# A change to a kernel

A Trainium2 kernel in raw Bass. Each change is traced through the code before it is run; then its result is given, and at the end why.

## The inputs

From the reference program:

~~~python
D_MODEL = 1024
BATCH = 1
SEQ = 1024
DEPTH = 1
D_MIX = D_MODEL
POOL_WIDTH = D_MIX // 4
POOL_WINDOWS = (2, 4, 8, 16)
N_POOL_GROUPS = len(POOL_WINDOWS)
POOL_GROUP_DIM = POOL_WIDTH // N_POOL_GROUPS
SSD_WIDTH = D_MIX - POOL_WIDTH
SSD_HEAD_DIM = 64
SSD_HEADS = SSD_WIDTH // SSD_HEAD_DIM
SSD_GROUPS = 4
SSD_HEADS_PER_GROUP = SSD_HEADS // SSD_GROUPS
SSD_STATE = 128
SSD_CONV = 4
SSD_CHUNK = 128
SSD_CONV_DIM = SSD_WIDTH + 2 * SSD_GROUPS * SSD_STATE
IN_PROJ_DIM = POOL_WIDTH + SSD_WIDTH + SSD_CONV_DIM + SSD_HEADS
N_EXPERT_GROUPS = 4
EXPERTS_PER_GROUP = 8
N_EXPERTS = N_EXPERT_GROUPS * EXPERTS_PER_GROUP
TOP_K = 2
EXPERT_FF = 512
MOE_BLOCK = 128
NORM_EPS = 1e-6
N_MIXERS = 4
HEAD_DIM = 64
N_Q_HEADS = D_MODEL // HEAD_DIM
N_KV_HEADS = 4
GQA_GROUP = N_Q_HEADS // N_KV_HEADS
ATTN_Q_DIM = N_Q_HEADS * HEAD_DIM
ATTN_KV_DIM = N_KV_HEADS * HEAD_DIM
ATTN_IN_DIM = ATTN_Q_DIM + 2 * ATTN_KV_DIM
SWA_WINDOW = 128
SWA_BLOCK = 128
MOBA_BLOCK = 256
def setup_inputs(seed=0):
    out = dict(first_inputs(seed))
    for name, value in second_inputs(seed + 1).items():
        if name != "x":
            out[name + "_2"] = value
    return out
def setup_inputs(seed=0):
    import zlib
    import numpy as np
    out = dict(_drawn_inputs(seed))
    spreads = {}
    factors = {'b_group': 6.06,
     'b_router': 4.984,
     'norm_mix_2': 5.799,
     'norm_ffn_2': 4.076,
     'swa_sinks_2': 31.464}
    for name, (base, spread) in spreads.items():
        noise = np.random.default_rng([zlib.crc32(name.encode()), seed]).standard_normal(out[name].shape)
        drawn = base * np.exp(spread * noise) if base else spread * noise
        out[name] = __import__('jax').numpy.asarray(drawn.astype(out[name].dtype))
    for name, factor in factors.items():
        out[name] = (out[name] * factor).astype(out[name].dtype)
    return out
~~~

## The kernel

This version passes the check below. Parts that the changes do not touch are left out, as marked.

~~~python
from contextlib import ExitStack, contextmanager
import concourse.bass as bass
from concourse import mybir
import numpy as np
ALU = mybir.AluOpType
ACT = mybir.ActivationFunctionType
AX = mybir.AxisListType
F32 = mybir.dt.float32
F32R = mybir.dt.float32r
I32 = mybir.dt.int32
P = 128
T = 1024
D = 1024
KT = D // P
NT = T // P
HALF = 512
# ... lines 17 to 19 left out
HEADS, HD, GROUPS, STATE = 12, 64, 4, 128
HPG = HEADS // GROUPS
CH = 128
NCH = T // CH
EG, EPG = 4, 8
NE = EG * EPG
FF = 512
TOK = 32
CT = P // TOK
EARLY = 3
NGRP = -(-(2 * T // TOK + NE - 1) // CT)
NTAB = NGRP * CT + CT
UT = KT + FF // P
NPAIR, RING, CODE = UT // 2, 17, 32
RING_AT = 6
IN_MIXER = 10
AHEAD = 6
FW, YW = FF // CT, D // CT
Q_HEADS, KV_HEADS = 16, 4
FFT = 2816 // P
# ... lines 40 to 68 left out
        self.sem = stage.sem("n_" + key)
# ... lines 70 to 110 left out
    def sb(self, name, shape, dt=F32):
        return self.ctx.enter_context(self.nc.sbuf_tensor(f"{self.name}_{name}", shape, dt))
    def ps(self, name, shape, dt=F32):
        return self.ctx.enter_context(self.nc.psum_tensor(f"{self.name}_{name}", shape, dt))
    def sem(self, name):
        self.sems.append(self.ctx.enter_context(self.nc.semaphore(f"{self.name}_{name}")))
        return self.sems[-1]
    def block(self):
        return self.nc.Block()
    def wait(self, eng, lane, name, i=None):
        count, per, trips = self.counts.get((self.name, lane.key, name), (CREDIT + 1, 0, 0))
        if trips and i is None:
            i = trips - 1
        eng.wait_ge(lane.sem, count + per * i if trips and per else count)
# ... lines 125 to 127 left out
        self.sem = {n: st.sem("s_" + n) for names in owner.values() for n in names}
# ... lines 129 to 135 left out
    def wait(self, e, name, step):
        e.wait_ge(self.sem[name], step + (self.lead + 1))
class Gemm:
    def __init__(self, st, kt=KT, psum=True, given=None, name="w"):
        self.st = st
# ... lines 141 to 157 left out
        raw, hi, lo = (x[:, b, 0:kt * P] for x in (self.raw, self.hi, self.lo))
# ... lines 159 to 179 left out
    def mult(self, pe, i, base, b, xh, xl, kt=KT, hs=(0, HALF), before=None, to=None):
# ... lines 181 to 198 left out
    def __init__(self, st, name, per=1):
        self.sem, self.per = st.sem("p_" + name), per
# ... lines 201 to 204 left out
    def wait(self, e, q, n=1):
        i, c = q
        at = self.per * (c + 2) + n
        e.wait_ge(self.sem, at if i is None else 2 * self.per * i + at)
# ... lines 209 to 215 left out
class Kernel:
# ... lines 217 to 227 left out
    def build(self, upto=None):
        nc = self.nc
        with ExitStack() as ctx:
            sb = lambda n, s, d=F32: ctx.enter_context(nc.sbuf_tensor(n, s, d))
# ... lines 232 to 237 left out
            x_at = nc.sbuf_base - 4 * KT * T
            self.s_xout = ctx.enter_context(nc.semaphore("x_out"))
            self.xt_dram = nc.dram_tensor("xt_scratch", (P, KT, T), F32).ap()
            self.acs_dram = nc.dram_tensor("acs_scratch", (NCH, HEADS, CH), F32).ap()
            self.h_dram = nc.dram_tensor("h_scratch", (T, D), F32).ap()
# ... lines 243 to 245 left out
            self.y_dram = nc.dram_tensor("y_scratch", (NGRP * P, D), F32).ap()
            with nc.sbuf_tensor("xh_mix", [P, KT, T], F32R) as self.xh, nc.sbuf_tensor("xl_mix", [P, KT, T], F32R) as self.xl:
                self.mixer_in()
                self.ssd()
                self.s_spill = ctx.enter_context(nc.semaphore("x_spilled"))
                self.weights = self.stage("moew")
# ... lines 252 to 257 stand in the diff
                self.weights.sb("room", [P, FF // P // 2 + RING, 2 * D])
                self.wup = self.places[:, 0:KT // 2, :].rearrange("p a (b d) -> p (a b) d", b=2)
                self.wdown = self.places[:, KT // 2:NPAIR, :].rearrange("p a (b d) -> p (a b) d", b=2)
                self.xg, self.idx = self.weights.sb("xg", [P, D]), self.weights.sb("idx", [P, 1], I32)
                self.s_idx, self.s_g = self.weights.sem("idx"), self.weights.sem("gathered")
                self.gate2 = self.weights.sb("gate2", [P, YW])
# ... lines 264 to 273 left out
    def const(self, name, rows=P):
        at = CONSTS[name]
        if at.start >= NEARLY:
            return self.late[0:rows, at.start - NEARLY:at.stop - NEARLY]
        return self.consts[0:rows, at]
    def rstd(self, st, sq_sum, total, rstd, name="rstd", after=None):
        def pe(e):
            after(e)
            for h in range(0, T, HALF):
                m = e.matmul(total[:, h:h + HALF], self.const("ones"), sq_sum[:, h:h + HALF], start=True, stop=True)
            st.pe(m, name + "_sum")
# ... lines 285 to 289 left out
        def act(e):
            st.wait(e, st.dve, name + "_inv")
            st.act(e.activation(rstd[:, :], rstd[:, :], ACT.Sqrt), name)
# ... lines 293 to 314 left out
        def act(e):
            if shift is not None:
                st.wait(e, st.dve, "mod")
            for k in range(KT):
                st.wait(e, st.dve, f"scaled{k}")
                if shift is None:
                    st.act(e.activation(self.xh[:, k, :], tmp[:, k % 4, :], ACT.Copy), f"hi{k}")
                else:
                    st.act(e.activation(self.xh[:, k, :], tmp[:, k % 4, :], ACT.Identity, bias=shift[:, k:k + 1]), f"hi{k}")
        def pool(e):
            for k in range(1, KT, 2) if shift is None else ():
                lo(e, k)
        return dve, act, pool
    def sum_squares(self, st, sq, acc, ready, each=lambda e, k: None):
        def act(e):
            ready(e)
            for k in range(KT):
                if k >= 2:
                    st.wait(e, st.dve, f"sq_added{k - 2}")
                each(e, k)
                st.act(e.activation(sq[:, k % 2, :], self.x[:, k, :], ACT.Square), f"sq{k}")
# ... lines 336 to 344 left out
    def modulation(self, st, wa, silu_c, s_wa, first, trips, per=3):
# ... lines 346 to 350 left out
        def dve(e, i):
            for k in range(per):
                e.wait_ge(s_wa[k], 16 * i + 16)
                e.scalar_tensor_tensor(wa[k], wa[k], 1.0, silu_c[:, :], ALU.mult, ALU.mult,
                                       accum_out=self.mod[:, bass.ds(per * i + (first + k), 1)]).then_inc(s_ada, 1)
# ... lines 356 to 364 left out
    def mixer_in(self):
# ... lines 366 to 368 left out
        PAD, NB, WA = 16, 4, 5
# ... lines 370 to 373 left out
        order = [t for k in range(KT) for t in (KT + k, k)] + [2 * KT, 2 * KT + 1, 46, 47]
        with self.stage("in") as st:
            g = Gemm(st)
            raw = st.sb("raw", [P, 2, PAD + T])
# ... lines 378 to 405 left out
            with st.block() as blk:
                @blk.sync
                def _(e):
                    def tokens(t):
                        e.dma_start(xtok[:, t, :], ins["x"][t]).then_inc(s_x[t], 16)
                    def ada(n):
                        if n >= WA:
                            e.wait_ge(s_first_ada, n - WA + 1)
                        e.dma_start(first_wa[:, n % WA, :], ins["w_ada"][order[n]]).then_inc(s_first_wa[n % WA], 16)
# ... lines 415 to 462 left out
                def _(e):
# ... lines 464 to 507 left out
                    ident = self.consts[0:HEADS, 0:HEADS]
# ... lines 509 to 638 left out
                def _(e):
# ... lines 640 to 644 left out
                    ones = slice(KT, 2 * KT)
# ... lines 646 to 649 left out
                    def ada(n):
                        e.wait_ge(s_first_wa[n % WA], 16 * (n // WA) + 16)
                        e.scalar_tensor_tensor(first_wa[:, n % WA, :], first_wa[:, n % WA, :], 1.0, silu_c, ALU.mult, ALU.mult,
                                               accum_out=self.mod[:, order[n]:order[n] + 1]).then_inc(s_first_ada, 1)
                    def inverse(q):
                        c = slice(NB * q, NB * q + NB)
                        st.wait(e, st.act, f"sq{NB * q + NB - 1}")
# ... lines 657 to 661 left out
                        st.dve(e.tensor_tensor(diag[q].rearrange("p (t n) -> p t n", n=P), self.const("ident").unsqueeze(1).to_broadcast([P, NB, P]),
                                               root[:, NB * q:NB * q + NB].unsqueeze(2).to_broadcast([P, NB, P]), ALU.mult), f"diag{q}")
# ... lines 664 to 716 left out
                    e.wait_ge(s_first_ada, len(order))
# ... lines 718 to 760 left out
                    for j in range(POOL_T):
# ... lines 762 to 774 left out
                        for half, src in ((0, s), (1, r)):
                            rows = slice(64 * half, 64 * half + 64)
# ... lines 777 to 788 left out
    def ssd(self):
# ... lines 790 to 793 left out
        with self.stage("ssd") as st:
# ... lines 795 to 807 left out
            s_row = [st.sem(f"row{b}") for b in range(3)]
# ... lines 809 to 823 left out
            with st.block() as blk:
                @blk.sync
                def _(e):
                    for c in range(NCH):
                        row = self.acs_dram[c].rearrange("h t -> (h t)").unsqueeze(0).to_broadcast([P, HEADS * CH])
                        if c >= 3:
                            wait(e, "y", c - 3)
                        e.dma_start(ce[c % 3], row).then_inc(s_row[c % 3], 16)
# ... lines 832 to 835 left out
                        if c == 3:
                            e.wait_ge(s_zeros, 1)
                            with e.Fori(2 * T // P, NGRP) as i:
                                e.dma_start(self.y_dram[bass.ds(i * P, P), :].rearrange("p (a d) -> p a d", a=2), zeros.unsqueeze(1).to_broadcast([P, 2, HALF])).then_inc(s_fill, 16)
# ... lines 840 to 844 left out
                def _(e):
                    steps.start(e, "pool")
                    d_skip = self.cols[:, COLS["d_skip"]]
                    e.tensor_tensor(skip[:, :, :], self.const("ident").unsqueeze(1).to_broadcast([P, SSD_T, P]),
                                    d_skip.unsqueeze(2).to_broadcast([P, SSD_T, P]), ALU.mult).then_inc(s_skip, 1)
# ... lines 850 to 908 left out
                def _(e):
                    steps.start(e, "act")
                    e.preload_act_table(ACT.Exp)
                    def exps(c):
                        b, row = c % 2, ce[c % 3]
# ... lines 914 to 991 left out
    def mixer_out(self):
# ... lines 993 to 995 left out
        with self.stage("mixout") as st:
# ... lines 997 to 1010 left out
            with st.block() as blk:
# ... lines 1012 to 1039 left out
                        st.pool(e.tensor_scalar(wide[:, k, :], self.const("ones"), shift[:, k:k + 1], None, ALU.mult), "wide")
# ... lines 1041 to 1045 left out
                def _(e):
# ... lines 1047 to 1055 left out
                    def spread(j):
                        if j:
                            st.wait(e, st.dve, f"normed1{j - 1}")
                        for q in range(2):
                            for h in range(2):
                                rows = slice(64 * h + 32 * q, 64 * h + 32 * q + 32)
# ... lines 1062 to 1160 left out
    def tables(self, sb):
        self.slots = sb("slots", [P, 2 * NT], I32)
        self.gates = sb("gates", [P, 2 * NT])
        self.expert_of = sb("expert_of", [P, NTAB], I32)
        self.copied_at, self.order = sb("copied_at", [P, NE], I32), sb("order", [P, NE], I32)
        self.groups = sb("groups", [P, 1], I32)
        self.rows = sb("rows", [P, NGRP + 2], I32)
        self.w_route, self.b_route = sb("w_route", [P, KT, EG + NE]), sb("b_route", [P, EG + NE])
        self.lg = self.w_route[:, :, :].rearrange("p k r -> p (k r)")
    def route(self):
# ... lines 1171 to 1187 stand in the diff
                if name not in W and n >= P and taken["at"] + n <= FF // P * D:
                    W[name] = spare[:, taken["at"]:taken["at"] + n]
                    taken["at"] += n
                elif name not in W:
                    W[name] = st.sb(name, [P, n])
                a = W[name][:, 0:n]
                if len(shape) == 2:
                    return a.rearrange("p (a b) -> p a b", b=shape[1])
# ... lines 1196 to 1205 stand in the diff
                def _(e):
                    e.dma_start(self.late[:, :], ins["consts"][:, NEARLY:NCONST]).then_inc(s_late, 16)
# ... lines 1208 to 1215 stand in the diff
                            st.wait(e, st.dve, "order")
                            o_reg = e.value_load(self.order[0:1, EARLY:EARLY + 1], min_val=0, max_val=NE - 1)
                        e.wait_ge(self.s_w[p], 16 * o)
                        e.dma_start(self.raw[:, at, :], self.expert_pair(o if o < EARLY else o_reg, p)).then_inc(self.s_w[p], 16)
                    e.wait_ge(self.s_spill, 16 * KT)
# ... lines 1221 to 1228 stand in the diff
                    for t in range(NT):
                        m = e.matmul(small[:, t:t + 1], self.acc_sq[:, t * P:(t + 1) * P], self.const("ones")[:, 0:1], start=True, stop=True)
                    st.pe(m, "sums")
                    def turn(t):
                        if t >= 2:
                            st.wait(e, st.act, f"htok{t - 2}")
                        for k in range(KT):
                            m = e.transpose(turned[t % 2][:, k * P:(k + 1) * P], x[:, k, t * P:(t + 1) * P], self.const("ident"))
                        st.pe(m, f"turned{t}")
                    for t in range(6):
                        turn(t)
                    st.wait(e, st.pool, "diag")
                    for j in range(CT):
# ... lines 1242 to 1251 stand in the diff
                    e.matmul(queue[:, 0:NE], units_p, at_p, start=True, stop=True)
# ... lines 1253 to 1268 stand in the diff
                    e.preload_act_table(ACT.Sqrt)
                    st.wait(e, st.dve, "inv")
                    st.act(e.activation(root[:, :], root[:, :], ACT.Sqrt), "root")
# ... lines 1272 to 1280 stand in the diff
                    st.act(e.activation(g_exp, g_exp, ACT.Exp), "g_exp")
                    st.wait(e, st.dve, "e_arg")
                    st.act(e.activation(e_exp, e_exp, ACT.Exp), "e_exp")
                    e.wait_ge(self.s_spill, 16 * KT)
                    for p in range(NPAIR):
                        if p == KT // 2:
                            st.wait(e, st.pe, "rows")
# ... lines 1288 to 1290 left out
                def _(e):
                    dve = st.dve
                    dve.start(e)
                    def do(ins, name=None):
                        dve(ins, name)
                        dve.settle()
                    def over(a, *shape):
                        return a.to_broadcast([P, *shape])
                    iota8 = self.const("iota8")
                    def first_largest(v, n, onehot, most):
                        eq, low = buf(f"eq{n}", NT, n), buf("low", NT)
                        do(e.tensor_reduce(most, v, AX.X, ALU.max))
                        do(e.tensor_tensor(eq, v, over(most.unsqueeze(2), NT, n), ALU.is_equal))
                        do(e.scalar_tensor_tensor(eq, eq, -64.0, over(iota8[:, 0:n].unsqueeze(1), NT, n), ALU.mult, ALU.add))
                        do(e.tensor_reduce(low, eq, AX.X, ALU.min))
                        do(e.tensor_tensor(onehot, eq, over(low.unsqueeze(2), NT, n), ALU.is_equal))
                    PADS = NE // 2
                    run = [buf(f"run{b}", PADS + NE) for b in range(2)]
                    for b in range(2):
                        do(e.memset(run[b][:, 0:PADS], 0.0))
                    e.wait_ge(s_late, 16)
                    st.wait(e, st.pe, "sums")
                    do(e.tensor_scalar(root[:, :], small[:, 0:NT], 1.0 / D, EPS, ALU.mult, ALU.add))
                    do(e.reciprocal(root[:, :], root[:, :]), "inv")
                    st.wait(e, st.act, "root")
                    do(e.tensor_tensor(lg, lg, over(root[:, :].unsqueeze(2), NT, R), ALU.mult))
                    do(e.tensor_tensor(lg, lg, over(self.b_route[:, :].unsqueeze(1), NT, R), ALU.add))
                    g_one, g_most = buf("g_one", NT, EG), buf("g_most", NT)
                    first_largest(lg[:, :, 0:EG], EG, g_one, g_most)
                    do(e.tensor_tensor(g_exp, lg[:, :, 0:EG], over(g_most.unsqueeze(2), NT, EG), ALU.subtract), "g_arg")
                    el = lg[:, :, EG:].rearrange("p t (g x) -> p t g x", g=EG)
                    prod, within = buf("prod", NT, EG, EPG), buf("within", NT, EPG)
                    g_wide = over(g_one.unsqueeze(3), NT, EG, EPG)
                    do(e.tensor_tensor(prod, el, g_wide, ALU.mult))
                    do(e.tensor_reduce(within, prod.rearrange("p t g x -> p t x g"), AX.X, ALU.add))
                    one, most = [buf(f"one{k}", NT, EPG) for k in range(2)], [buf(f"most{k}", NT) for k in range(2)]
# ... lines 1327 to 1329 left out
                    do(e.tensor_tensor(e_exp, most[1], most[0], ALU.subtract), "e_arg")
                    hot = [buf(f"hot{k}", NT, EG, EPG) for k in range(2)]
                    for k in range(2):
# ... lines 1333 to 1347 stand in the diff
                    do(e.scalar_tensor_tensor(key, cnt, float(NE), self.const("prio"), ALU.mult, ALU.add))
                    do(e.tensor_tensor(cut, key[0:NE, :], ident_p, ALU.mult))
                    do(e.tensor_reduce(own, cut, AX.X, ALU.add))
                    do(e.tensor_scalar(cut, key[0:NE, :], own, None, ALU.is_gt))
                    do(e.tensor_reduce(more, cut, AX.X, ALU.add))
                    do(e.tensor_scalar(at_p, self.const("rank_at", rows=NE), more, None, ALU.is_equal))
                    do(e.tensor_scalar(nb, cnt, 1.0 / TOK, (TOK - 1) / (2.0 * TOK), ALU.mult, ALU.add))
                    do(e.tensor_scalar(nb, nb, ROUND, -ROUND, ALU.add, ALU.add))
                    do(e.tensor_tensor(cut, nb[0:NE, :], ident_p, ALU.mult))
                    do(e.tensor_reduce(units, cut, AX.X, ALU.add))
                    do(e.tensor_scalar(units_p, self.const("ones", rows=NE), units, None, ALU.mult), "at")
                    st.wait(e, st.pe, "queue")
                    do(e.tensor_copy(run[0][:, PADS:], queue[:, 0:NE]))
# ... lines 1361 to 1363 left out
                    end, start = run[1][:, PADS:], buf("start", NE)
                    do(e.tensor_tensor(start, end, queue[:, 0:NE], ALU.subtract))
# ... lines 1366 to 1377 stand in the diff
                    do(e.tensor_scalar(blocks, blocks, ROUND, -ROUND, ALU.add, ALU.add))
                    do(e.scalar_tensor_tensor(in_block, blocks, -float(P), slot, ALU.mult, ALU.add))
# ... lines 1380 to 1391 stand in the diff
                    do(e.tensor_scalar(first, first, 1.0, None, ALU.max))
                    do(e.tensor_copy(self.copied_at[:, :], first))
                    begun, ng = buf("begun", NGRP), buf("ng", 1)
                    do(e.tensor_tensor(begun, over(end[:, NE - 1:NE], NGRP), self.const("group_steps"), ALU.is_gt))
# ... lines 1396 to 1405 stand in the diff
                    do(e.tensor_scalar(turns, turns, ROUND, -ROUND, ALU.add, ALU.add))
                    do(e.tensor_scalar(ring, row, float(NPAIR), float(NPAIR + RING_AT), ALU.mult, ALU.add))
                    do(e.scalar_tensor_tensor(ring, turns, -float(RING), ring, ALU.mult, ALU.add))
                    do(e.tensor_tensor(ring, ring, changed, ALU.mult))
                    do(e.scalar_tensor_tensor(ring, row, float(CODE), ring, ALU.mult, ALU.add))
                    do(e.tensor_copy(self.expert_of[0:1, :], ring))
                    psum_, den = buf("g_sum", NT), buf("den", NT)
                    st.wait(e, st.act, "g_exp")
                    do(e.tensor_reduce(psum_, g_exp, AX.X, ALU.add))
# ... lines 1415 to 1419 left out
    def place(self, o, p):
        return (NPAIR * o + p + RING_AT) % RING
    def expert_pair(self, x, p):
        src, n = (self.ins["w13"], p) if p < KT // 2 else (self.ins["w2"], p - KT // 2)
        return src[x, n] if isinstance(x, int) else src[bass.ds(x, 1), n].rearrange("o p d -> (o p) d")
    def experts(self):
        raw, s_w = self.raw, self.s_w
# ... lines 1427 to 1429 left out
        with self.stage("moe") as st:
            wup, wdown = self.wup, self.wdown
            xg, idx, s_idx, s_g = self.xg, self.idx, self.s_idx, self.s_g
# ... lines 1433 to 1446 left out
            expert = lambda e, v: e.value_load(self.expert_of[0:1, bass.ds(v, 1)], min_val=0, max_val=CODE * NE - 1)
# ... lines 1448 to 1450 left out
            flat = lambda w, t, n: w[:, t:t + n, :].rearrange("p t d -> p (t d)")
            rows = lambda j: slice(TOK * j, TOK * (j + 1))
# ... lines 1453 to 1462 left out
            def copy_down(e, k, v, o):
                t, n = DOWN[k]
                e.wait_ge(s_w[t // 2], o // CODE * 16 + 16)
                e.wait_ge(s_downfree, FF // P * v + (t - KT + n))
# ... lines 1467 to 1498 left out
            with st.block() as blk:
                @blk.sync
                def _(e):
# ... lines 1502 to 1510 left out
                    source = e.value_load(self.order[0:1, EARLY:EARLY + 1], min_val=0, max_val=NE - 1)
                    load(EARLY, NPAIR - 1, 0, copied(1), source)
                    with e.Fori(1, NE - 3) as i:
                        gone = copied(i)
                        source = e.value_load(self.order[0:1, bass.ds(i + 3, 1)], min_val=0, max_val=NE - 1)
# ... lines 1516 to 1530 left out
                def _(e):
                    def gather(g):
                        e.nop(nofuse=True)
                        e.tensor_copy(idx[:, :], self.rows[:, g:g + 1] if isinstance(g, int) else self.rows[:, bass.ds(g, 1)]).then_inc(s_idx, 1)
                        e.wait_ge(s_idx, g + 1)
# ... lines 1536 to 1542 stand in the diff
                    gather(1)
                    e.wait_ge(s_g, 32)
                    e.wait_ge(s_xturn, 2)
                    gather(2)
                    with e.Fori(0, NGRP - 1) as i:
                        with e.If(i + 1 < n):
                            e.wait_ge(s_g, 16 * i + 48)
                            e.wait_ge(s_xturn, i + 3)
                            gather(i + 3)
                    e.wait_ge(s_g, 16 * n + 32)
                @blk.tensor
                def _(e):
                    n = ngroups(e)
                    e.sem_inc(s_upfree, KT)
                    e.sem_inc(s_downfree, FF // P)
                    def turn_x(g):
                        e.wait_ge(s_g, 16 * g + 16)
                        for k in range(KT):
                            m = e.transpose(xturn[:, k * P:(k + 1) * P], xg[:, k * P:(k + 1) * P], self.const("ident"))
# ... lines 1562 to 1642 left out
                def _(e):
# ... lines 1644 to 1649 left out
                    def turn_a(v):
                        e.wait_ge(s_act, v + 1)
                        e.wait_ge(s_downfree, FF // P * v + FF // P)
                        e.nop(nofuse=True)
                        e.transpose(at[:, :], act_[:, :]).then_inc(s_at, 1)
                    def y_out(v, u, g):
                        e.wait_ge(s_downfree, FF // P * v + 2 * (FF // P))
# ... lines 1657 to 1660 left out
                        b = g % 2 if isinstance(g, int) else bass.ds(g % 2, 1)
                        to = ysb[:, b, u, :] if isinstance(g, int) else ysb[:, b, u, :].rearrange("p o c -> p (o c)")
                        e.tensor_tensor(to, yp[u % 2][:, 0:YW], self.gate2[:, :], ALU.mult).then_inc(s_yout, 1)
                    def group(g, unit, first=False):
                        x = {} if first else {-1: expert(e, unit(-1))}
                        for u in range(CT):
# ... lines 1667 to 1671 left out
                            if u == 0:
                                x[1] = expert(e, unit(u + 1))
                            if u >= 2 or not first:
                                y_out(unit(u - 2), (u - 2) % CT, g if u >= 2 else g - 1)
                            def more():
                                if u == 0:
                                    x[0] = expert(e, unit(u))
                                if u < CT - 1:
                                    x[u + 2] = expert(e, unit(u + 2))
                            if u == 0 and not first:
                                copy_x_last(e, g)
# ... lines 1683 to 1691 stand in the diff
                            group(i + 1, lambda u: CT * i + (CT + u))
                    gated(CT * n + (CT - 1), CT - 1)
                    turn_a(CT * n + (CT - 1))
                    copy_down(e, "dve", CT * n + (CT - 1), final)
                    y_out(CT * n + (CT - 2), CT - 2, n)
                    y_out(CT * n + (CT - 1), CT - 1, n)
    def middle(self):
# ... lines 1699 to 1701 left out
        HT = NT // 2
# ... lines 1703 to 1707 left out
        with self.stage("mid") as st:
            g = Gemm(st, psum=False)
            g.acc = [st.ps(f"acc{b}", [P, HALF]) for b in range(2)]
            later = [st.sb(f"y{k}", [P, 2, D]) for k in range(2)]
            ys = lambda k, n: self.qkv[:, QKV - 2 * HT + 2 * n + k, :] if n < HT else later[k][:, n % 2, :]
            rows = [self.acc_sq[:, :].rearrange("p (r t) -> p r t", r=2), st.sb("rows1", [P, 2, HALF])]
            weigh = self.w_route[:, :, 0:TOK]
            squared = [sq[:, 0, :], sq[:, 1, :], rows[1][:, :, :].rearrange("p r t -> p (r t)"), self.acc_sq[:, :]]
            squared += [*squared[0:3], ys(0, NT - 1)]
            small, root, fold = st.sb("small", [P, 2, 2 * HT]), st.sb("root", [P, 2, 2 * HT]), st.sb("fold", [P, KT])
# ... lines 1718 to 1721 left out
            s_g = [st.sem(f"g{n}") for n in range(NT)]
# ... lines 1723 to 1726 left out
            with st.block() as blk:
# ... lines 1728 to 1739 left out
                def _(e):
                    def gather(n):
                        if n >= HT + 2:
                            st.wait(e, st.pe, f"turned{n - 2}")
                        for k in range(2):
                            at = n + NT * k
                            e.indirect_dma_start(out=ys(k, n), out_offset=None, in_=self.y_dram,
                                                 in_offset=bass.IndirectOffsetOnAxis(ap=self.slots[:, at:at + 1], axis=0)).then_inc(s_g[n], 16)
# ... lines 1748 to 1824 left out
                def _(e):
                    st.act.start(e)
                    e.preload_act_table(ACT.Sqrt)
                    def scale(n):
                        e.wait_ge(s_g[n], 32)
# ... lines 1830 to 1845 left out
                    def row(h, r):
# ... lines 1847 to 1871 left out
                def _(e):
# ... lines 1873 to 1893 left out
                    def squares(h):
# ... lines 1895 to 1899 left out
                        both = chunks(diag[:, 0, :])[:, :, 0::TOK // 2].rearrange("p c r -> p r c")
# ... lines 1901 to 1918 left out
                            st.dve(e.tensor_scalar(diag[:, t, :], self.const("ident"), root[:, h, at:at + 1], None, ALU.mult), f"diag{h}{r}")
                    def evict(h, j):
                        g.ready(e, j // 2, QKV * h, j % 2)
                        if j == 0:
                            st.wait(e, st.act, f"rows{h}1")
                        g.empty(e.tensor_tensor(self.qkv[:, j, half(h)], g.acc[j % 2][:, :], rows[h][:, 1, :], ALU.mult))
                    def renorm(h, k):
                        if k == 0:
                            st.wait(e, st.act, f"rows{h}0")
# ... lines 1928 to 1964 left out
    def attention(self):
# ... lines 1966 to 1968 left out
        with self.stage("att") as st:
# ... lines 1970 to 1973 left out
            small = lambda name: st.sb(name, [P, KV_HEADS, G4])
# ... lines 1975 to 1995 left out
            def both(u):
                return [(j, 4 * (u // 2) + j) for j in (2 * (u % 2), 2 * (u % 2) + 1)]
            with st.block() as blk:
# ... lines 1999 to 2077 left out
                def _(e):
# ... lines 2079 to 2089 left out
                    def even(u):
                        wait(e, "turned", both(u)[0][1])
# ... lines 2092 to 2112 left out
                def _(e):
# ... lines 2114 to 2125 left out
                    def shift(u):
                        wait(e, "scored", both(u)[1][1])
# ... lines 2128 to 2136 left out
                    def odd(u):
                        wait(e, "turned", both(u)[1][1])
# ... lines 2139 to 2178 left out
    def tail(self):
# ... lines 2180 to 2183 left out
        with self.ff as st:
# ... lines 2185 to 2220 left out
            prod, w_hi, w_lo, summed = (PerPair(st, n, k) for n, k in (("product", 7), ("w_hi", 7), ("w_lo", 7), ("summed", 4)))
# ... lines 2222 to 2232 left out
            with st.block() as blk:
                @blk.sync
                def _(e):
# ... lines 2236 to 2303 left out
                    def load_block(n, b):
                        prod.wait(e, Q((NPR, NPR + FF_DOWN)[n] - 1), b + 1)
# ... lines 2306 to 2340 left out
                    for k in range(FF_LAST):
                        prod.wait(e, LASTD, 2 if k < K2 else 4)
# ... lines 2343 to 2351 left out
                def _(e):
# ... lines 2353 to 2371 left out
                    prod.wait(e, LASTD, 2)
                    gd.split(e, 0, 0, 0, kt=FF_LAST)
                    prod.wait(e, LASTD, 4)
# ... lines 2375 to 2379 left out
                def _(e):
# ... lines 2381 to 2453 left out
                    for c in range(NPR, NPR + NDN):
                        q, d = Q(c), Q(c - NPR)
                        before = pair_at(d, -2)
                        for p in range(7):
# ... lines 2458 to 2461 left out
                            else:
                                drained.wait(e, *{0: (before, 7), 1: (before, 6), 2: (d, 1), 3: (before, 4), 4: (d, 3), 5: (d, 2), 6: (d, 5)}[p])
# ... lines 2464 to 2505 left out
                def _(e):
# ... lines 2507 to 2511 left out
                    def high(q, p, after=True):
                        if after:
                            prod.wait(e, pair_at(q, -1), p + 1)
# ... lines 2515 to 2519 left out
                    def keep(q, s, n):
                        prod.wait(e, q, n + 1)
# ... lines 2522 to 2559 left out
                    prod.wait(e, q0, 1)
# ... lines 2561 to 2565 left out
                    prod.wait(e, q0, 2)
                    keep_as(q0, 0, 1)
                    prod.wait(e, q0, 3)
# ... lines 2569 to 2577 left out
                    prod.wait(e, q1, 1)
# ... lines 2579 to 2582 left out
                    prod.wait(e, q1, 2)
# ... lines 2584 to 2588 left out
                    prod.wait(e, q1, 3)
                    step.wait(e, q0, 2)
                    keep_as(q1, 1, 2)
                    prod.wait(e, q1, 1)
# ... lines 2593 to 2680 left out
                def _(e):
# ... lines 2682 to 2752 left out
                    def corner(q, s):
                        prod.wait(e, q, 5)
# ... lines 2755 to 2759 left out
                    def gate_sum(q, s, h):
                        t = (t0, t1)[h][s]
                        prod.wait(e, q, 4 if h == 0 else 6)
# ... lines 2763 to 2769 left out
                    def times_up(q, s, h, n, made=lambda q: prod.wait(e, q, 7)):
# ... lines 2771 to 2788 left out
                    st.dve(e.tensor_tensor(diag, self.const("ident").unsqueeze(1).to_broadcast([P, NT, P]),
                                           rt[:, :].unsqueeze(2).to_broadcast([P, NT, P]), ALU.mult), "diag")
# ... lines 2791 to 2794 left out
                    for h in range(2):
                        by_root(q0, 0, h, lambda: silu.wait(e, q0, h + 1), step)
                        times_up(q0, 0, h, h + 3, lambda q: prod.wait(e, q1, 1))
# ... lines 2798 to 2839 left out
                    def drain(q, p):
                        d, (ja, jb) = down_pair(q), down_tiles(q)
                        j, h = ((ja, 0), (jb, 1), (ja, 1), (ja, 0), (jb, 1), (ja, 1), (jb, 0))[p]
                        prod.wait(e, q, p + 1)
# ... lines 2844 to 2913 left out
def layout(a):
# ... lines 2915 to 2966 left out
    rows = down.reshape(FFT, P, D)
# ... lines 2968 to 3003 left out
~~~

## The check

Each version is built for the chip and then run in the instruction-level simulator with its race detector on. The run must end, and the outputs must be finite and agree with the reference within bounds. A version can fail by a data race, a semaphore race, a deadlock, NaN or inf, wrong values, a read of memory that it has not written, or a refusal by the build. The simulator fills memory that was never written with NaN and refuses most reads of bytes that still belong to an earlier tile.

## Change 1, to the kernel above

~~~diff
--- before.py
+++ after.py
@@ -252,6 +252,7 @@
                 self.s_w = [self.weights.sem(f"w{p}") for p in range(UT // 2)]
                 self.s_copied = [self.weights.sem(f"copied{p}") for p in range(NPAIR)]
                 self.places = nc.alloc_sbuf_tensor_at("places", [P, NPAIR + RING, 2 * D], F32, offset=x_at)
+                self.hot_r = nc.alloc_sbuf_tensor_at("hot_r", [P, FF // P * D], F32R, offset=x_at + 4 * KT * D)
                 self.raw = self.places[:, NPAIR:, :]
                 self.mixer_out()
             with self.weights:
@@ -1171,17 +1172,20 @@
         ins, nc, x = self.ins, self.nc, self.x
         R, NB = EG + NE, NGRP + 2
         with self.stage("route") as st:
-            HTOK = RING_AT - NT // 2
-            htok = lambda t: self.raw[:, HTOK + t // 2, t % 2 * D:(t % 2 + 1) * D]
+            HBUF = 4
+            HTOK = RING_AT - HBUF // 2
+            htok = lambda t: self.raw[:, HTOK + t % HBUF // 2, t % 2 * D:(t % 2 + 1) * D]
             root = st.sb("root", [P, NT])
             self.late, s_late = st.sb("late", [P, NCONST - NEARLY]), st.sem("late")
             spare = self.wdown.rearrange("p t d -> p (t d)")
-            one_p = spare[:, 0:2 * NT * P].rearrange("p (n t) -> p n t", t=P)
             taken = {"at": 2 * NT * P}
             turned = [st.ps(f"turned{b}", [P, D]) for b in range(2)]
+            exact = st.sb("exact", [P, 2, P], F32R)
+            ones_r, before_r = exact[:, 0, :], exact[:, 1, :]
             ranks, small, queue, wide2 = (st.ps(n, [P, HALF]) for n in ("ranks", "small", "queue", "wide2"))
             diag = self.xg
-            s_h = st.sem("h")
+            s_h = [st.sem(f"h{b}") for b in range(HBUF)]
+            stored = 16 * (NT // HBUF)
             W = {}
             def buf(name, *shape):
                 n = int(np.prod(shape))
@@ -1196,10 +1200,14 @@
                 if len(shape) == 3:
                     return a.rearrange("p (a b c) -> p a b c", b=shape[1], c=shape[2])
                 return a
-            both, one_g = buf("both", NT * NE), buf("one_g", 2 * NT, NB)
+            one_p_r = self.hot_r[:, 0:2 * NT * P].rearrange("p (n t) -> p n t", t=P)
+            both = self.hot_r[:, taken["at"]:taken["at"] + NT * NE]
+            taken["at"] += NT * NE
+            one_g_r = self.hot_r[:, taken["at"]:taken["at"] + 2 * NT * NB].rearrange("p (n t) -> p n t", t=NB)
+            one_g = buf("one_g", 2 * NT, NB)
             g_exp, e_exp = buf("g_exp", NT, EG), buf("e_exp", NT)
             expert = buf("expert", 1)
-            units_p, at_p, start_p = buf("units_p", P)[0:NE, :], buf("at_p", NE)[0:NE, :], buf("start_p", NE)[0:NE, :]
+            units_p, at_p, start_p = buf("units_p", P)[0:NE, :], buf("at_p", NE)[0:NE, :], st.sb("start_p", [P, NE], F32R)[0:NE, :]
             lg = self.lg.rearrange("p (t r) -> p t r", r=R)
             with st.block() as blk:
                 @blk.sync
@@ -1208,8 +1216,9 @@
                     for n in range(IN_MIXER, RING + AHEAD):
                         o, p = n // NPAIR, n % NPAIR
                         at = self.place(o, p)
-                        if at == HTOK:
-                            e.wait_ge(s_h, 16 * NT)
+                        if HTOK <= at < RING_AT:
+                            for b in range(2):
+                                e.wait_ge(s_h[2 * (at - HTOK) + b], stored)
                         if n >= RING:
                             e.wait_ge(self.s_copied[n - RING], 2)
                         if (o, p) == (EARLY, 0):
@@ -1221,8 +1230,19 @@
                 @blk.gpsimd
                 def _(e):
                     st.pool.start(e)
+                    e.wait_ge(s_late, 16)
+                    st.pool(e.tensor_copy(ones_r, self.const("ones")))
+                    st.pool(e.tensor_copy(before_r, self.const("before")), "exact")
                     for k in range(KT):
                         st.pool(e.tensor_scalar(diag[:, k * P:(k + 1) * P], self.const("ident"), self.mod[:, 40 + k:41 + k], None, ALU.mult), "diag")
+                    for b in range(HBUF):
+                        e.wait_ge(s_h[b], stored)
+                    st.wait(e, st.pe, "gate2")
+                    st.wait(e, st.dve, "rows")
+                    e.tensor_copy(self.idx[:, :], self.rows[:, 0:1]).then_inc(self.s_idx, 1)
+                    e.wait_ge(self.s_idx, 1)
+                    e.indirect_dma_start(out=self.xg[:, :], out_offset=None, in_=self.h_dram,
+                                         in_offset=bass.IndirectOffsetOnAxis(ap=self.idx[:, 0:1], axis=0)).then_inc(self.s_g, 16)
                 @blk.tensor
                 def _(e):
                     st.pe.start(e)
@@ -1242,10 +1262,15 @@
                         m = e.matmul(wide2[TOK * j:TOK * (j + 1), 0:YW], self.const("ones")[:, 0:TOK], diag[:, YW * j:YW * (j + 1)],
                                      start=True, stop=True, tile_position=(0, TOK * j))
                     st.pe(m, "gate2")
+                    st.wait(e, st.pool, "exact")
                     st.wait(e, st.dve, "chosen")
-                    e.matmul(ranks[:, 0:NT * NE], self.const("before"), both, start=True, stop=True)
-                    m = e.matmul(ranks[:, NT * NE:2 * NT * NE], self.const("ones"), both, start=True, stop=True)
-                    st.pe(m, "ranked")
+                    m = e.matmul(ranks[:, NT * NE:2 * NT * NE], ones_r, both, start=True, stop=True)
+                    st.pe(m, "totals")
+                    e.matmul(ranks[:, 0:NT * NE], before_r, both, start=True, stop=False, skip_group_check=True)
+                    for t in range(NT - 1):
+                        one_tile = both[:, t * NE:(t + 1) * NE].unsqueeze(1).to_broadcast([P, NT - 1 - t, NE])
+                        m = e.matmul(ranks[:, (t + 1) * NE:NT * NE].rearrange("p (t x) -> p t x", x=NE), ones_r, one_tile,
+                                     start=False, stop=False, skip_group_check=True)
                     for t in range(6, NT):
                         turn(t)
                     st.wait(e, st.dve, "at")
@@ -1253,16 +1278,17 @@
                     m = e.matmul(queue[0:1, NE:2 * NE], self.const("tokid", rows=NE)[:, 0:1], at_p, start=True, stop=True)
                     st.pe(m, "queue")
                     st.wait(e, st.dve, "start")
-                    m = e.matmul(queue[:, 2 * NE:3 * NE], self.const("ones", rows=NE), start_p, start=True, stop=True)
+                    m = e.matmul(ranks[:, 0:NT * NE].rearrange("p (t x) -> p t x", x=NE), ones_r[0:NE, :],
+                                 start_p.unsqueeze(1).to_broadcast([NE, NT, NE]), start=False, stop=True, skip_group_check=True)
                     st.pe(m, "starts")
+                    st.wait(e, st.dve, "expert")
+                    m = e.matmul(queue[0:1, P:2 * P], expert, self.const("ident"), start=True, stop=True)
+                    st.pe(m, "expert_row")
                     for n in range(2 * NT):
                         if n % NT == 0:
                             st.wait(e, st.dve, f"one_p{n // NT}")
-                        m = e.matmul(small[:, NT:NT + NB], one_p[:, n, :], one_g[:, n, :], start=(n == 0), stop=(n == 2 * NT - 1))
+                        m = e.matmul(small[:, NT:NT + NB], one_p_r[:, n, :], one_g_r[:, n, :], start=(n == 0), stop=(n == 2 * NT - 1))
                     st.pe(m, "rows")
-                    st.wait(e, st.dve, "expert")
-                    m = e.matmul(small[0:1, P:2 * P], expert, self.const("ident"), start=True, stop=True)
-                    st.pe(m, "expert_row")
                 @blk.scalar
                 def _(e):
                     st.act.start(e)
@@ -1272,9 +1298,11 @@
                     st.act.settle()
                     for t in range(NT):
                         st.wait(e, st.pe, f"turned{t}")
+                        if t >= HBUF:
+                            e.wait_ge(s_h[t % HBUF], 16 * (t // HBUF))
                         st.act(e.activation(htok(t), turned[t % 2][:, :], ACT.Copy, scale=root[:, t:t + 1]), f"htok{t}")
                         st.act.settle()
-                        e.dma_start(self.h_dram[t * P:(t + 1) * P, :], htok(t)).then_inc(s_h, 16)
+                        e.dma_start(self.h_dram[t * P:(t + 1) * P, :], htok(t)).then_inc(s_h[t % HBUF], 16)
                     st.wait(e, st.pe, "gate2")
                     st.act(e.activation(self.gate2[:, :], wide2[:, 0:YW], ACT.Copy))
                     st.wait(e, st.dve, "g_arg")
@@ -1333,15 +1361,9 @@
                         do(e.tensor_tensor(hot[k], over(one[k].unsqueeze(2), NT, EG, EPG), g_wide, ALU.mult))
                     flat = [buf(f"hot{k}", NT * NE) for k in range(2)]
                     do(e.tensor_tensor(both, flat[0], flat[1], ALU.add), "chosen")
-                    st.wait(e, st.pe, "ranked")
-                    rank, tot = buf("rank", NT, NE), one_p[:, NT:NT + 2, :].rearrange("p a b -> p (a b)").rearrange("p (t x) -> p t x", x=NE)
-                    upto, cnt = buf("prod", NT, NE), buf("cnt", NE)
-                    do(e.tensor_copy(tot, ranks[:, NT * NE:2 * NT * NE].rearrange("p (t x) -> p t x", x=NE)))
-                    do(e.memset(upto[:, 0, :], 0.0))
-                    for t in range(1, NT):
-                        do(e.tensor_tensor(upto[:, t, :], upto[:, t - 1, :], tot[:, t - 1, :], ALU.add))
-                    do(e.tensor_tensor(cnt, upto[:, NT - 1, :], tot[:, NT - 1, :], ALU.add))
-                    do(e.tensor_tensor(rank, ranks[:, 0:NT * NE].rearrange("p (t x) -> p t x", x=NE), upto, ALU.add))
+                    st.wait(e, st.pe, "totals")
+                    cnt = buf("cnt", NE)
+                    do(e.tensor_reduce(cnt, ranks[:, NT * NE:2 * NT * NE].rearrange("p (t x) -> p x t", x=NE), AX.X, ALU.add))
                     nb, key, cut = buf("nb", NE), buf("key", NE), buf("cut", NE)[0:NE, :]
                     ident_p = self.const("ident", rows=NE)[:, 0:NE]
                     own, more, units, starts = (buf(n, 1)[0:NE, :] for n in ("own", "more", "units", "starts"))
@@ -1366,12 +1388,15 @@
                     do(e.tensor_tensor(cut, start[0:NE, :], at_p, ALU.mult))
                     do(e.tensor_reduce(starts, cut, AX.X, ALU.add))
                     do(e.tensor_scalar(start_p, ident_p, starts, float(TOK), ALU.mult, ALU.mult), "start")
+                    ended = buf("ended", NE)
+                    do(e.tensor_scalar(ended, end, self.const("tokid")[:, 0:1], None, ALU.is_le))
+                    do(e.tensor_reduce(expert, ended, AX.X, ALU.add))
+                    do(e.tensor_scalar(expert, expert, float(NE - 1), None, ALU.min), "expert")
+                    do(e.tensor_copy(self.order[0:1, :], queue[0:1, NE:2 * NE]), "order")
                     st.wait(e, st.pe, "starts")
-                    do(e.tensor_tensor(rank, rank, over(queue[:, 2 * NE:3 * NE].unsqueeze(1), NT, NE), ALU.add))
-                    do(e.tensor_copy(self.order[0:1, :], queue[0:1, NE:2 * NE]), "order")
                     slot = buf("slot", 2 * NT)
                     for k in range(2):
-                        do(e.tensor_tensor(flat[k], flat[k], buf("rank", NT * NE), ALU.mult))
+                        do(e.tensor_tensor(flat[k], flat[k], ranks[:, 0:NT * NE], ALU.mult))
                         do(e.tensor_reduce(slot[:, k * NT:(k + 1) * NT], buf(f"hot{k}", NT, NE), AX.X, ALU.add))
                     in_block, blocks = buf("in_block", 2 * NT), buf("blocks", 2 * NT)
                     do(e.tensor_scalar(blocks, slot, 1.0 / P, -(P - 1) / (2.0 * P), ALU.mult, ALU.add))
@@ -1380,12 +1405,8 @@
                     do(e.tensor_tensor(one_g, over(blocks.unsqueeze(2), 2 * NT, NB), over(self.const("iota128")[:, 0:NB].unsqueeze(1), 2 * NT, NB), ALU.is_equal))
                     for k in range(2):
                         c = slice(k * NT, (k + 1) * NT)
-                        do(e.tensor_tensor(one_g[:, c, :], one_g[:, c, :], over(self.const("tokid").unsqueeze(2), NT, NB), ALU.mult))
-                        do(e.tensor_tensor(one_p[:, c, :], over(in_block[:, c].unsqueeze(2), NT, P), over(self.const("iota128").unsqueeze(1), NT, P), ALU.is_equal), f"one_p{k}")
-                    ended = buf("ended", NE)
-                    do(e.tensor_scalar(ended, end, self.const("tokid")[:, 0:1], None, ALU.is_le))
-                    do(e.tensor_reduce(expert, ended, AX.X, ALU.add))
-                    do(e.tensor_scalar(expert, expert, float(NE - 1), None, ALU.min), "expert")
+                        do(e.tensor_tensor(one_g_r[:, c, :], one_g[:, c, :], over(self.const("tokid").unsqueeze(2), NT, NB), ALU.mult))
+                        do(e.tensor_tensor(one_p_r[:, c, :], over(in_block[:, c].unsqueeze(2), NT, P), over(self.const("iota128").unsqueeze(1), NT, P), ALU.is_equal), f"one_p{k}")
                     do(e.tensor_copy(self.slots[:, :], slot))
                     first = buf("first", NE)
                     do(e.scalar_tensor_tensor(first, start, 1.0, end, ALU.add, ALU.min))
@@ -1396,10 +1417,11 @@
                     do(e.tensor_reduce(ng, begun, AX.X, ALU.add))
                     do(e.tensor_scalar(ng, ng, -1.0, None, ALU.add))
                     do(e.tensor_copy(self.groups[:, :], ng))
+                    st.wait(e, st.pe, "rows")
+                    do(e.tensor_copy(self.rows[:, :], small[:, NT:NT + NB]), "rows")
                     st.wait(e, st.pe, "expert_row")
-                    do(e.tensor_copy(self.rows[:, :], small[:, NT:NT + NB]), "rows")
                     row, ring, turns, changed = (buf(n, NTAB)[0:1, :] for n in ("row", "ring", "turns", "changed"))
-                    do(e.tensor_copy(row, small[0:1, P:P + NTAB]))
+                    do(e.tensor_copy(row, queue[0:1, P:P + NTAB]))
                     do(e.memset(changed[:, 0:1], 1.0))
                     do(e.tensor_tensor(changed[:, 1:], row[:, 1:], row[:, 0:NTAB - 1], ALU.is_gt))
                     do(e.tensor_scalar(turns, row, float(NPAIR) / RING, (RING_AT + 0.5) / RING - 0.5, ALU.mult, ALU.add))
@@ -1536,7 +1558,6 @@
                         e.nop(nofuse=True)
                         e.indirect_dma_start(out=xg[:, :], out_offset=None, in_=self.h_dram,
                                              in_offset=bass.IndirectOffsetOnAxis(ap=idx[:, 0:1], axis=0)).then_inc(s_g, 16)
-                    gather(0)
                     n = ngroups(e)
                     e.wait_ge(s_g, 16)
                     e.wait_ge(s_xturn, 1)
@@ -1683,9 +1704,9 @@
                             copy_up(e, "dve", unit(u + 1), UP_DVE, x[u + 1], more)
                             if u == CT - 1:
                                 copy_x(e, "dve", g + 1)
-                    final = expert(e, CT * n + (CT - 1))
                     copy_x(e, "dve", 0)
                     copy_x_last(e, 0)
+                    final = expert(e, CT * n + (CT - 1))
                     group(0, lambda u: u, True)
                     with e.Fori(0, NGRP - 1) as i:
                         with e.If(i < n):
~~~

### Trace

1. Hunks in order.
 - `hot_r`: an F32R tensor at `x_at + 4*KT*D`.
 - Route head: `htok` ring of 4, `exact` (F32R), four `s_h` semaphores.
 - Buffers: `one_p_r`, `both` and `one_g_r` are views of `hot_r`; `start_p` is its own F32R tensor.
 - Sync: waits before loads into raw 4 and 5.
 - Pool: makes `exact`, and issues the first gather.
 - PE: totals first, then prefix sums accumulated into `ranks`; `expert_row` moves to the `queue` bank.
 - ACT: `htok` reuse waits.
 - DVE: `cnt` by reduction; `expert` and `order` earlier; slots read from `ranks`; `rows` copied before `expert_row`.
 - Experts: `gather(0)` removed, `final` moved.

2. Does `hot_r` cover the `wdown` bytes? One pair of `places` is 2*1024*4 = 8192 bytes. `wdown` starts at pair 4, byte 32768, and `4*KT*D` = 32768. It holds 4096 words. `one_p_r` takes 0..2047, `both` 2048..2303, and `one_g_r` 2304..2719 (NB = 26, 16*26 = 416). `taken["at"]` is 2304 when `buf("one_g", ...)` is called, so `one_g` and `one_g_r` share bytes. The multiply by `tokid` is element-for-element in place. The alias is consistent.

3. Can ACT's copies into `wdown` overtake scratch reads? `if p == KT // 2: st.wait(e, st.pe, "rows")` remains, and `rows` follows every matmul on `both`, `one_p_r` and `one_g_r`. DVE's tables used after `rows` have 100 elements or fewer, below the P threshold for `spare`. That wait closes it.

4. `htok` ring: t = 0, 1 use raw 4; t = 2, 3 use raw 5; t = 4 returns to raw 4, first half. For t = 4 ACT waits `s_h[0] >= 16`; for t = 7 it waits `s_h[3] >= 16`. Each semaphore has one DMA in flight and ends at 32 = `stored`. Sync: n = 15 gives place 4 and waits on `s_h[0]` and `s_h[1]`; n = 16 gives place 5 and waits on 2 and 3. Places 2 and 3 no longer hold `htok`. No mixed increments meet a wait.

5. First gather: Pool waits `stored` on all four, PE `gate2` (last reader of `diag`, which is `xg`), and DVE `rows`. It then copies `idx`, increments `s_idx` to 1, waits 1, and gathers with `s_g` += 16. In experts, `gather(1)` waits `s_idx >= 2`, after `e.wait_ge(s_g, 16)` has protected `idx`. Both counts match those left by the removed `gather(0)`.

6. Pool's `exact`: written after `s_late`, and PE waits `st.pool, "exact"` before its first use. Pool touches SBUF only. Both operands of each new matmul are F32R, including `ones_r[0:NE, :]` with `start_p`.

7. Arithmetic of `ranks`: `before_r` starts cols 0..255. t = 0 adds tile 0's totals to cols 32..255, shape [128, 7, 32]; t = 3 adds to 128..255, [128, 4, 32]; t = 6 adds to 224..255, [128, 1, 32]. Each tile receives the totals of all earlier ones, as `upto` did. The `starts` matmul adds the expert start to all eight tiles. `start_p` holds multiples of 32 near 3000 at most, about seven significant bits, and the hots are 0 or 1. Token numbers, if 0..1023 as the use implies, need ten bits. Does the second `start=True` damage the totals in cols 256..511? `first_mm` clears bits and not data, per the Trainium skill's PSUM page, so the totals stay readable. The values come out right if the accesses do not collide.

8. Is DVE's read of the totals ordered against PE? `ranks` is `[P, HALF]` fp32, 512*4 = 2048 bytes: exactly one bank, all four quadrants. PE runs:
 `m = e.matmul(ranks[:, NT * NE:2 * NT * NE], ones_r, both, ...)`, `st.pe(m, "totals")`, then at once `e.matmul(ranks[:, 0:NT * NE], before_r, both, start=True, ...)` and seven more matmuls into the same bank.
 DVE runs `st.wait(e, st.pe, "totals")` and then `tensor_reduce(cnt, ranks[:, NT * NE:2 * NT * NE]...)`.
 The semaphore lets DVE begin just while PE has these eight matmuls queued, and no PE wait stands between them. PE's next DVE wait is `at`, after the writes. Previously the `ranked` increment came on the last write to the bank, so the removed wait did cover this. The bytes (cols 0..255 against 256..511) are disjoint, but the Trainium skill's PSUM page says a TensorE write and a VectorE read in one bank and quadrant collide even at disjoint columns, and asks for guarding by bank.

9. The same question for `queue`. DVE signals `expert` and next runs `tensor_copy(self.order[0:1, :], queue[0:1, NE:2 * NE])`, before waiting for `starts`. PE, having issued `starts`, waits `expert` and writes `queue[0:1, P:2 * P]`. Both sit in the same bank, quadrant 0, at cols 32..63 against 128..255. Neither side waits for the other, so this is a second unordered pair. The old `expert_row` wrote `small`, and DVE waited for it before reading `rows` there.

10. The remaining reads. `flat[k] * ranks` has one PSUM input and follows `starts`, the last write to `ranks`. The copy into `self.rows` reads `small` after `rows`, with nothing later written there. `row` from `queue` follows `expert_row`.

11. A cycle? PE needs `start` and `expert`, both signalled by DVE before its wait for `starts`. `one_p0` and `one_p1` follow `starts`, and `rows` follows them. Pool needs `rows` only at its end. No cycle forms. Moving `final` past `copy_x` and `copy_x_last` keeps it ahead of `group(0, ...)` and its later use; the bodies of those copies are left out.

12. Space: `exact` adds 1024 bytes and `start_p` 128; the total cannot be formed.

13. Weighing: values, counts and aliases hold. The `totals` read beside the `before_r` writes is unordered on every schedule and is met first; the `order` copy beside `expert_row` is second. The remaining doubt is whether the detector works by bank or only by bytes. The expected result is a PSUM bank conflict on `ranks`.

Verdict before the run: it fails with a data race (chance of passing: 36 in 100).

### Result

The version failed with a data race.

~~~text
PsumBankConflict: PSUM bank conflict (core 0): DVE READ(route_ranks) and the earlier PE WRITE(route_ranks) both use PSUM bank 4, partitions 0-31, and nothing orders them: the earlier instruction is PE instruction #2164 and engine DVE is only synchronized with PE instructions through #2156.
Prior Instruction I-3754 :  PE Matmult out=[dt.float32@route_ranks_set+224:[[512, 128], [1, 32]]] in=[dt.float32r@hot_r_2706_set+2240:[[4096, 128], [1, 32]], dt.float32r@route_exact_set:[[256, 128], [1, 128]]] start_tensor_calc=False stop_tensor_calc=False tile_size=(128, 128) tile_position=(0, 0) 
Current Instruction I-3926 : DVE TensorReduce wait:S[route_n_pe]>=409 out=[dt.float32@route_cnt_set:[[32, 128], [1, 32]]] in=[dt.float32@route_ranks_set+256:[[512, 128], [1, 32], [32, 8]]] op=AluOpType.add axis=AxisListType.X  update:S[route_n_dve]++1
~~~

## Trying a fix

Step 8 found this: I-3926 is the `cnt` reduction, synchronized through PE #2156 (`totals`), and #2164 (I-3754) is the t = 6 prefix matmul, eight later. PE must wait for that read, since no PSUM bank is spare. Step 9's `queue` pair needs the `order` count.

~~~diff
--- before.py
+++ after.py
@@ -1267,4 +1267,5 @@
                     m = e.matmul(ranks[:, NT * NE:2 * NT * NE], ones_r, both, start=True, stop=True)
                     st.pe(m, "totals")
+                    st.wait(e, st.dve, "counted")
                     e.matmul(ranks[:, 0:NT * NE], before_r, both, start=True, stop=False, skip_group_check=True)
                     for t in range(NT - 1):
@@ -1282,5 +1283,5 @@
                                  start_p.unsqueeze(1).to_broadcast([NE, NT, NE]), start=False, stop=True, skip_group_check=True)
                     st.pe(m, "starts")
-                    st.wait(e, st.dve, "expert")
+                    st.wait(e, st.dve, "order")
                     m = e.matmul(queue[0:1, P:2 * P], expert, self.const("ident"), start=True, stop=True)
                     st.pe(m, "expert_row")
@@ -1364,5 +1365,5 @@
                     st.wait(e, st.pe, "totals")
                     cnt = buf("cnt", NE)
-                    do(e.tensor_reduce(cnt, ranks[:, NT * NE:2 * NT * NE].rearrange("p (t x) -> p x t", x=NE), AX.X, ALU.add))
+                    do(e.tensor_reduce(cnt, ranks[:, NT * NE:2 * NT * NE].rearrange("p (t x) -> p x t", x=NE), AX.X, ALU.add), "counted")
                     nb, key, cut = buf("nb", NE), buf("key", NE), buf("cut", NE)[0:NE, :]
                     ident_p = self.const("ident", rows=NE)[:, 0:NE]
~~~

The prefix matmuls now follow the `cnt` read, and `expert_row` follows both `expert` and the `order` copy. DVE reaches `counted` needing only `totals`, and `order` needing only `queue`, so neither wait closes a cycle. No space is added. The new name relies on left-out lane bookkeeping that likely records any name. A fault further on, in the aliases of `hot_r`, the early gather or left-out readers, could have been hidden; passing is still more likely. Chance of passing: 80 in 100.

The patched version passed the check.

The run confirms both waits build and close no cycle; the `order` wait was never tested alone, and no chip ran it. It cures the fault, giving up overlap of the `cnt` read with the prefix matmuls. "since no PSUM bank is spare" compels no wait: `small`, cols 256..511, could hold the totals. "needing only `totals`" omits `sums`, `root` and `s_late`, none of which needs either new wait. The bookkeeping remark guessed at left-out lines.

## Why change 1 failed

The Trainium skill's PSUM page gives the rule: accesses by two engines to one bank and quadrant must be ordered, even at disjoint columns. Before the change, `ranked` was signalled by the last matmul of its phase into `ranks`, so DVE's wait covered both. A chip would be exposed too (not run): the page gives `PSUM_COLLISION`, status 1004 and wrong data for colliding reads.

The trace in hindsight. Step 8 decided it, by asking which writes to the bank PE issues after the `totals` signal.

Recounts hold: NGRP 24, NB 26, `one_g_r` 2304..2719, places 4 and 5 for n = 15 and 16, `stored` 32.

The first run settles step 13's doubt: the detector reports a pair with disjoint columns, so for these two engines' accesses to PSUM it goes by bank and partitions, not bytes. Step 9's pair on `queue` was not reported, and the run ended at the first conflict. The patched version orders it by having PE wait for `order`, so whether the check would have named it stays untested. The pass bears out steps 2 to 7 as a whole, in values and counts. Step 11 left the bodies of `copy_x` and `copy_x_last` open. Step 12 is wrong to count 128 bytes added for `start_p`: `buf("start_p", NE)` has 32 elements, below the P threshold, so it already was an `st.sb` tensor of 128 bytes, and its replacement adds none.

To carry over. When matmuls are added or reordered around a completion signal, list every later write to the same PSUM bank and quadrant that PE issues before it next waits for the reader; disjoint columns do not make a VectorE or ScalarE read beside those writes safe.
